# A change to a kernel

A Trainium2 kernel in raw Bass. Each change is traced through the code before it is run; then its result is given, and at the end why.

## The inputs

From the reference program:

~~~python
D_MODEL = 1024
BATCH = 1
SEQ = 256
DEPTH = 2
N_META = 16
M_HEADS = 4
M_DQK = 128
M_DV = D_MODEL // M_HEADS
CHUNK = 64
PAD_FRONT = CHUNK - N_META
CONV_WIDTH = D_MODEL
CONV_K = 3
N_GROUPS = 4
EXP_PER_GROUP = 4
N_EXPERTS = N_GROUPS * EXP_PER_GROUP
TOP_K = 2
D_EXPERT = 256
EPS = 1e-6
F_BIAS = 3.0
QK_W = M_HEADS * M_DQK
V_W = M_HEADS * M_DV
IN_WIDTHS = (QK_W, QK_W, V_W, M_HEADS, M_HEADS, V_W, CONV_WIDTH, CONV_WIDTH, CONV_WIDTH, CONV_WIDTH)
IN_TOTAL = sum(IN_WIDTHS)
kernel_name = 'hybrid_mlstm_shortconv_hmoe'
_drawn_inputs = setup_inputs
def setup_inputs(seed: int = 0) -> dict:
    key = jax.random.key(seed)
    ks = jax.random.split(key, 18)
    def nrm(k, shape, scale):
        return jax.random.normal(k, shape, jnp.float32) * scale
    b_if = jnp.concatenate([nrm(ks[4], (DEPTH, M_HEADS), 0.1),
                            F_BIAS + nrm(ks[5], (DEPTH, M_HEADS), 0.5)], axis=-1)
    return {
        'x': nrm(ks[0], (BATCH, SEQ, D_MODEL), 1.0),
        'meta_tokens': nrm(ks[1], (N_META, D_MODEL), 1.0),
        'norm_mix': 1.0 + nrm(ks[2], (DEPTH, D_MODEL), 0.05),
        'w_in': nrm(ks[3], (DEPTH, D_MODEL, IN_TOTAL), D_MODEL ** -0.5),
        'b_if': b_if,
        'conv_w': nrm(ks[6], (DEPTH, CONV_K, CONV_WIDTH), CONV_K ** -0.5),
        'mh_gain': 1.0 + nrm(ks[7], (DEPTH, V_W), 0.05),
        'w_out': nrm(ks[8], (DEPTH, D_MODEL, D_MODEL), D_MODEL ** -0.5),
        'norm_ffn': 1.0 + nrm(ks[9], (DEPTH, D_MODEL), 0.05),
        'w_group': nrm(ks[10], (DEPTH, D_MODEL, N_GROUPS), D_MODEL ** -0.5),
        'b_group': nrm(ks[11], (DEPTH, N_GROUPS), 0.01),
        'w_router': nrm(ks[12], (DEPTH, D_MODEL, N_EXPERTS), D_MODEL ** -0.5),
        'b_router': nrm(ks[13], (DEPTH, N_EXPERTS), 0.01),
        'w_gate': nrm(ks[14], (DEPTH, N_EXPERTS, D_MODEL, D_EXPERT), D_MODEL ** -0.5),
        'w_up': nrm(ks[15], (DEPTH, N_EXPERTS, D_MODEL, D_EXPERT), D_MODEL ** -0.5),
        'w_down': nrm(ks[16], (DEPTH, N_EXPERTS, D_EXPERT, D_MODEL), D_EXPERT ** -0.5),
        'norm_final': 1.0 + nrm(ks[17], (D_MODEL,), 0.05),
    }
def setup_inputs(seed=0):
    import zlib
    import numpy as np
    out = dict(_drawn_inputs(seed))
    spreads = {}
    factors = {'b_router': 2.761}
    for name, (base, spread) in spreads.items():
        noise = np.random.default_rng([zlib.crc32(name.encode()), seed]).standard_normal(out[name].shape)
        drawn = base * np.exp(spread * noise) if base else spread * noise
        out[name] = jnp.asarray(drawn.astype(out[name].dtype))
    for name, factor in factors.items():
        out[name] = (out[name] * factor).astype(out[name].dtype)
    return out
~~~

## The kernel

This version passes the check below. Parts that the changes do not touch are left out, as marked.

~~~python
from contextlib import ExitStack
import concourse.bass as bass
from concourse import mybir
F32 = mybir.dt.float32
F16 = mybir.dt.float16
BF16 = mybir.dt.bfloat16
ALU = mybir.AluOpType
ACT = mybir.ActivationFunctionType
AX = mybir.AxisListType
P = 128
DEPTH = 2
D = 1024
KT = D // P
N_META = 16
SEQ = 256
T = N_META + SEQ
HEADS = 4
DV = D // HEADS
EPS = 1e-6
CONV_K = 3
N_GROUPS, PER_GROUP = 4, 4
EXPERTS = N_GROUPS * PER_GROUP
D_EXPERT = 256
FT = D_EXPERT // P
W_SCALE = 64.0
UNSCALE = 1.0 / W_SCALE
FAR = 1e30
TT = 3
TP = TT * P
T_START = [0, P, 2 * P]
T_SIZE = [P, P, T - 2 * P]
R_START = [0, P, T - P]
CAUSAL_AT = [0, T, T + (T - P)]
CAUSAL_W = [T, T - P, T - 2 * P]
CAUSAL = sum(CAUSAL_W)
Q, K, V0, GM0, CX0, CC0, CB0, GC0, PER_HEAD = 0, 1, 2, 4, 6, 8, 10, 12, 14
DENSE = HEADS * PER_HEAD + KT
RING = 7
SLOTS = 64
PAIRS = EXPERTS // 2
QUADS = EXPERTS // 4
KP = KT // 2
GU_TILES = 2 * KP
PER_PAIR = GU_TILES + 2 * FT
MOE = PAIRS * PER_PAIR
C_MIX = 0
C_FFN = C_MIX + KT
C_GAIN = C_FFN + KT
C_CONV = C_GAIN + KT
C_GATE = C_CONV + CONV_K * KT
C_ROUTE = C_GATE + KT * 2 * HEADS
N_ROUTE = N_GROUPS + EXPERTS
C_BIF = C_ROUTE + KT * N_ROUTE
C_BROUTE = C_BIF + 1
C_ALL = C_BROUTE + N_ROUTE
F_ROW = 32
GROWS = F_ROW + HEADS
OPEN = 1
class Chain:
    def __init__(self, eng, sem, base, total):
        self.eng, self.sem, self.base, self.total, self.n = eng, sem, base, total, 0
    def step(self, ins):
        ins.then_inc(self.sem, 1)
        self.n += 1
    def settle(self):
        self.eng.wait_ge(self.sem, self.base + self.n)
    def end(self):
        assert self.n == self.total, (self.sem, self.n, self.total)
def ring_use(l, use, slot):
    return l * ((DENSE - slot + RING - 1) // RING) + use
def build(nc, h_in, params, norm_final, dense_w, moe_w, out):
    with ExitStack() as ctx:
        def sb(name, shape, dt=F32):
            return ctx.enter_context(nc.sbuf_tensor(name, shape, dt))
        def pb(name, shape, dt=F32):
            return ctx.enter_context(nc.psum_tensor(name, shape, dt))
        def sem(name):
            return ctx.enter_context(nc.semaphore(name))
# ... lines 79 to 84 left out
        rstd = sb("rstd", [P, T])
# ... lines 86 to 121 left out
        lg = sb("lg", [P, TT, N_ROUTE])
        rt = sb("rt", [P, 12, TT, EXPERTS])
        small = sb("small", [P, 24, TT])
        iota_e = sb("iota_e", [P, TT, 4])
        gate_n = sb("gate_n", [P, TT, EXPERTS])
        sel = sb("sel", [P, TT, EXPERTS], F16)
        pos1 = sb("pos1", [P, TT, EXPERTS])
        place = sb("place", [P, SLOTS])
        before = sb("before", [P, P], F16)
        one_h = sb("one_h", [P, P], F16)
        ident_h = sb("ident_h", [P, P], F16)
        fresh = sb("fresh", [P, TT])
        xn_hi = sb("xn_hi", [P, TT, D], F16)
        xn_lo = sb("xn_lo", [P, TT, D], F16)
        pick = sb("pick", [P, TT, 4 * SLOTS], F16)
        gate_q = sb("gate_q", [P, 2, TT, 4], F16)
        slot_gate = sb("slot_gate", [P, 2])
        back = sb("back", [P, 2, T], F16)
        xg = x_parts[:, :, :, :].rearrange("p a k t -> p (a k t)").bitcast(F32)[:, 0:KT * 4 * SLOTS]\
            .rearrange("p (k s) -> p k s", k=KT)
        sg = sig_m[:, :, :].rearrange("p a t -> p (a t)")[:, 0:2 * D_EXPERT].rearrange("p (a f) -> p a f", a=2)
        hid = sig_c[:, :, :].rearrange("p a t -> p (a t)")[:, 0:2 * D_EXPERT].rearrange("p (a f) -> p a f", a=2)
        hid_t = scratch[:, 0:2 * FT * P].rearrange("p (a f s) -> p a f s", a=2, f=FT)
        ys_hi = y_hi[:, :, :].rearrange("p k t -> p (k t)")[:, 0:2 * D].rearrange("p (a d) -> p a d", a=2)
        ys_lo = y_lo[:, :, :].rearrange("p k t -> p (k t)")[:, 0:2 * D].rearrange("p (a d) -> p a d", a=2)
# ... lines 147 to 150 left out
        misc = pb("misc", [P, 512])
        misc_h = misc[:, :].bitcast(F16)
        BACK_AT = 64
# ... lines 154 to 157 left out
        padded = sem("padded")
        raw_landed = [sem(f"raw_landed{i}") for i in range(RING)]
        hi_done = sem("hi_done")
        lo_done = sem("lo_done")
        tiles_done = sem("tiles_done")
        m_landed = [sem(f"m_landed{i}") for i in range(PER_PAIR)]
        gu_done = sem("gu_done")
        down_done = sem("down_done")
        prep_done = sem("prep_done")
        sq_ready = sem("sq_ready")
        ms_ready = sem("ms_ready")
        std_ready = sem("std_ready")
# ... lines 170 to 208 left out
        route_step = sem("route_step")
        exp_in_ready = sem("exp_in_ready")
        exp_ready = sem("exp_ready")
        xn_turned = sem("xn_turned")
        xn_hi_ready = sem("xn_hi_ready")
        xn_lo_ready = sem("xn_lo_ready")
        sel_ready = sem("sel_ready")
        pos_ps = sem("pos_ps")
        pos_ready = sem("pos_ready")
        gate_q_ready = sem("gate_q_ready")
        pick_ready_q = sem("pick_ready_q")
        gathered = sem("gathered")
        xg_ready = sem("xg_ready")
        slots_ps = sem("slots_ps")
        slot_gate_ready = sem("slot_gate_ready")
        back_ready = sem("back_ready")
        sg_ready = sem("sg_ready")
        silu_ready = sem("silu_ready")
        hid_ready = sem("hid_ready")
        hid_turned = sem("hid_turned")
        hid_t_ready = sem("hid_t_ready")
        ys_hi_ready = sem("ys_hi_ready")
        ys_lo_ready = sem("ys_lo_ready")
        combined = sem("combined")
        h_added = sem("h_added")
        out_stored = sem("out_stored")
        wide = [num[:, 0, :], num[:, 1, :], num[:, 2, :], acc[0][:, :], acc[1][:, :], b_s[:, :]]
        def y_ps(p, dh):
            return num[:, dh, :] if p == 0 else acc[dh][:, :]
        block = ctx.enter_context(nc.Block())
        N_CONST = 11
        @block.sync
        def _(sp):
            sp.dma_start(h_t[:, :, :], h_in).then_inc(h_loaded, 16)
            sp.dma_start(prm_all[:, :, :], params).then_inc(prm_loaded, 16)
            sp.dma_start(fin_gain[:, :], norm_final).then_inc(prm_loaded, 16)
            def load_dense(l, n, slot):
                sp.wait_ge(lo_done, l * DENSE + n + 1)
                sp.dma_start(raw[:, slot, :], dense_w[l, n]).then_inc(raw_landed[slot], 16)
            def load_pair(l, pair, number):
                for i in range(PER_PAIR):
                    if i < GU_TILES:
                        sp.wait_ge(gu_done, number * KP + i // 2 + 1)
                    else:
                        sp.wait_ge(down_done, number * FT + (i - GU_TILES) // 2 + 1)
                    sp.dma_start(m_raw[:, i, :], moe_w[l, pair * PER_PAIR + i]).then_inc(m_landed[i], 16)
            with sp.Fori(0, DEPTH) as l:
                for n in range(RING):
                    load_dense(l, n, n)
                load_pair(l, 0, l * PAIRS)
                with sp.Fori(0, HEADS) as h:
                    for i in range(PER_HEAD):
                        load_dense(l, RING + h * PER_HEAD + i, i % RING)
                load_dense(l, DENSE - 1, (DENSE - 1) % RING)
                with sp.Fori(1, PAIRS) as pair:
                    load_pair(l, pair, l * PAIRS + pair)
            for k in range(KT):
                sp.wait_ge(x_ready, 2 * DEPTH * KT + k + 1)
                sp.dma_start(out[:, k, :], norm_buf[:, k, N_META:]).then_inc(out_stored, 16)
            sp.wait_ge(out_stored, 16 * KT)
        @block.gpsimd
        def _(pool):
            pool.memset(ones[:, :], 1.0).then_inc(consts, 1)
            pool.memset(ident[:, :], 0.0).then_inc(zeroed, 1)
            pool.memset(ahead[:, :], 0.0).then_inc(zeroed, 1)
            pool.wait_ge(zeroed, 2)
            pool.affine_select(out=ident[:, :], in_=ident[:, :], compare_op=ALU.not_equal, fill=1.0,
                               base=0, pattern=[[-1, P]], channel_multiplier=1).then_inc(consts, 1)
            pool.wait_ge(consts, 2)
            pool.tensor_copy(ident_b[:, :], ident[:, :]).then_inc(consts, 1)
            for at, w in zip(CAUSAL_AT, CAUSAL_W):
                pool.affine_select(out=ahead[:, at:at + w], in_=ahead[:, at:at + w], compare_op=ALU.is_ge,
                                   fill=FAR, base=0, pattern=[[1, w]], channel_multiplier=-1).then_inc(consts, 1)
            pool.memset(eps[:, :], EPS).then_inc(consts, 1)
            pool.memset(half[:, :], -0.5).then_inc(consts, 1)
            pool.tensor_copy(ident_h[:, :], ident[:, :]).then_inc(consts, 1)
            pool.memset(one_h[:, :], 1.0).then_inc(zeroed, 1)
            pool.memset(fresh[:, :], 1.0).then_inc(zeroed, 1)
            pool.wait_ge(zeroed, 4)
            pool.affine_select(out=before[:, :], in_=one_h[:, :], compare_op=ALU.is_ge, fill=0.0,
                               base=-1, pattern=[[1, P]], channel_multiplier=-1).then_inc(consts, 1)
            pool.affine_select(out=fresh[:, TT - 1:TT], in_=fresh[:, TT - 1:TT], compare_op=ALU.is_ge, fill=0.0,
                               base=-(P - T_SIZE[TT - 1]), pattern=[[0, 1]], channel_multiplier=1)\
                .then_inc(consts, 1)
            with pool.Fori(0, DEPTH) as l:
                with pool.Fori(0, HEADS) as h:
                    hd = l * HEADS + h
                    pool.wait_ge(var_ready, hd + 1)
                    pool.tensor_tensor(stat[:, 4, :], stat[:, 3, :], half[:, :], ALU.pow).then_inc(pow_ready, 1)
        @block.scalar
        def _(act):
            def hi_dense(l, n, slot, use):
                act.wait_ge(raw_landed[slot], (ring_use(l, use, slot) + 1) * 16)
                act.wait_ge(tiles_done, l * DENSE + n + 1)
                act.activation(w_hi[:, slot, :], raw[:, slot, :], ACT.Copy, scale=W_SCALE).then_inc(hi_done, 1)
            def norm(i):
                for k in range(KT):
                    act.activation(norm_buf[:, k, :], h_t[:, k, :], ACT.Square).then_inc(sq_ready, 1)
                act.wait_ge(ms_ready, i + 1)
                act.activation(rstd[:, :], misc[:, 0:T], ACT.Sqrt, bias=eps[:, 0:1], scale=1.0 / D)\
                   .then_inc(std_ready, 1)
            def norm_hi(l):
                for k in range(KT):
                    act.wait_ge(x_ready, 2 * l * KT + k + 1)
                    act.activation(x_hi[:, k, :], norm_buf[:, k, :], ACT.Copy).then_inc(x_hi_ready, 1)
            act.wait_ge(h_loaded, 16)
            act.wait_ge(consts, N_CONST)
            with act.Fori(0, DEPTH) as l:
                for n in range(3):
                    hi_dense(l, n, n, 0)
                act.wait_ge(h_added, OPEN + l * QUADS * KT)
                norm(l * 2)
                norm_hi(l)
                act.wait_ge(f_abs_ready, l + 1)
                act.activation(f_exp, f_abs, ACT.Exp, scale=-1.0)\
                   .then_inc(f_exp_ready, 1)
                act.wait_ge(f_exp_ready, l + 1)
                act.activation(f_log, f_exp, ACT.Ln, bias=1.0)\
                   .then_inc(f_log_ready, 1)
                act.wait_ge(m_row_ready, l + 1)
# ... lines 329 to 337 left out
                with act.Fori(0, HEADS) as h:
                    hd = l * HEADS + h
                    tile0 = l * DENSE + h * PER_HEAD
                    for i in range(PER_HEAD):
# ... lines 342 to 357 left out
                        if i in (GM0, GM0 + 1, CX0, CX0 + 1, GC0, GC0 + 1):
                            act.wait_ge(tiles_done, RING + tile0 + i + 1)
                            if i == GM0:
                                act.wait_ge(ym_ready, OPEN + hd * 2)
                            if i == GC0:
                                act.wait_ge(y_ready, OPEN + hd)
                            dst, func, ready = {GM0: (sig_m, ACT.Sigmoid, sig_m_ready), CX0: (cx, ACT.Copy, cx_ready),
                                                GC0: (sig_c, ACT.Sigmoid, sig_c_ready)}[i - i % 2]
# ... lines 366 to 372 left out
                norm(l * 2 + 1)
                for t in range(TT):
                    for half_d in range(2):
                        i = t * 2 + half_d
                        act.wait_ge(xn_turned, l * 2 * TT + i + 1)
                        act.activation(xn_hi[:, t, half_d * 512:(half_d + 1) * 512], wide[i][:, :], ACT.Copy)\
                           .then_inc(xn_hi_ready, 1)
                act.wait_ge(exp_in_ready, l + 1)
                act.activation(small[:, 8:13, :], small[:, 0:5, :], ACT.Exp).then_inc(exp_ready, 1)
                with act.Fori(0, QUADS) as q:
                    qd = l * QUADS + q
                    for kp in range(KP):
                        act.wait_ge(gathered, qd * KP + kp + 1)
                        act.activation(xg[:, 2 * kp:2 * kp + 2, :],
                                       [b_s, b_t][kp % 2][:, :].rearrange("p (k s) -> p k s", k=2), ACT.Copy)\
                           .then_inc(xg_ready, 1)
                    for p in range(2):
                        pr = qd * 2 + p
                        act.wait_ge(gu_done, KP + (pr + 1) * KP)
                        act.activation(sg[:, p, :], acc[p][:, 0:D_EXPERT], ACT.Sigmoid).then_inc(sg_ready, 1)
                    for p in range(2):
                        pr = qd * 2 + p
                        act.wait_ge(hid_turned, pr + 1)
                        act.activation(hid_t[:, p, :, :],
                                       [b_s, b_t][p][:, 0:FT * P].rearrange("p (f s) -> p f s", f=FT), ACT.Copy)\
                           .then_inc(hid_t_ready, 1)
                    act.wait_ge(combined, OPEN + qd * KT)
                    for p in range(2):
                        pr = qd * 2 + p
                        act.wait_ge(down_done, FT + (pr + 1) * FT)
                        for dh in range(2):
                            act.activation(ys_hi[:, p, dh * 512:(dh + 1) * 512], y_ps(p, dh), ACT.Copy)\
                               .then_inc(ys_hi_ready, 1)
            act.wait_ge(h_added, OPEN + DEPTH * QUADS * KT)
            norm(2 * DEPTH)
        PREP, GATE, HEAD, ROUTE = 5, 9, 14, 34
        @block.vector
        def _(dve):
            init = Chain(dve, padded, 0, 11)
            init.step(dve.memset(k_t[:, :], 0.0))
            init.step(dve.memset(v_t[:, :, :], 0.0))
            init.step(dve.memset(s_w[:, :, :], 0.0))
            init.step(dve.memset(v_n[:, :, DV:DV + 1], 1.0))
            init.step(dve.memset(u[:, :, 0:CONV_K - 1], 0.0))
            init.step(dve.memset(a_floor[:, :], 1.0))
            init.step(dve.memset(one_row[:, :], 1.0))
            init.step(dve.memset(gate_hi[:, :, :], 0.0))
            init.step(dve.memset(gate_lo[:, :, :], 0.0))
            init.step(dve.memset(place[:, :], 1.0))
            init.settle()
            init.step(dve.tensor_tensor_scan(place[:, :], place[:, :], place[:, :], 0.0, ALU.mult, ALU.add))
            init.end()
            dve.memset(rstd[0:1, 0:1], 0.0).then_inc(lo_done, RING)
            dve.memset(rstd[0:1, 1:2], 0.0).then_inc(tiles_done, RING)
            dve.memset(rstd[0:1, 2:3], 0.0).then_inc(gu_done, KP)
            dve.memset(rstd[0:1, 3:4], 0.0).then_inc(down_done, FT)
            for n, s in enumerate((ym_ready, sig_c_ready, hm_ready, y_ready, h_added, combined, back_ready,
                                   ys_lo_ready)):
                dve.memset(rstd[0:1, 4 + n:5 + n], 0.0).then_inc(s, OPEN)
            for e in range(4):
                dve.memset(iota_e[:, :, e:e + 1], float(e)).then_inc(padded, 1)
            dve.wait_ge(padded, 11 + 4)
            dve.wait_ge(prm_loaded, 32)
            dve.wait_ge(consts, N_CONST)
            dve.wait_ge(h_loaded, 16)
            def lo_dense(l, n, slot):
                dve.wait_ge(hi_done, l * DENSE + n + 1)
                dve.scalar_tensor_tensor(w_lo[:, slot, :], raw[:, slot, :], W_SCALE, w_hi[:, slot, :],
                                         ALU.mult, ALU.subtract).then_inc(lo_done, 1)
            def norm(i, gain, l=None):
                dve.wait_ge(std_ready, i + 1)
                dve.reciprocal(rstd[:, :], rstd[:, :]).then_inc(rstd_ready, 1)
                dve.wait_ge(rstd_ready, i + 1)
                def low(k):
                    dve.wait_ge(x_hi_ready, l * KT + k + 1)
                    dve.tensor_tensor(x_lo[:, k, :], norm_buf[:, k, :], x_hi[:, k, :], ALU.subtract)\
                       .then_inc(x_lo_ready, 1)
                for k in range(KT):
                    dve.scalar_tensor_tensor(norm_buf[:, k, :], h_t[:, k, :], gain[:, k:k + 1], rstd[:, :],
                                             ALU.mult, ALU.mult).then_inc(x_ready, 1)
                    if l is not None and k:
                        low(k - 1)
                if l is not None:
                    low(KT - 1)
            with dve.Fori(0, DEPTH) as l:
                prep = Chain(dve, prep_done, l * PREP, PREP)
                prep.step(dve.tensor_scalar(prm[:, :], prm_all[:, l, :], 1.0, None, ALU.mult))
                prep.settle()
                gw = prm[:, C_GATE:C_ROUTE].rearrange("p (k g) -> p k g", k=KT)
                for g, row in ((0, 0), (HEADS, F_ROW)):
                    prep.step(dve.tensor_scalar(gate_hi[:, :, row:row + HEADS], gw[:, :, g:g + HEADS], W_SCALE, None,
                                                ALU.mult))
                prep.settle()
                for g, row in ((0, 0), (HEADS, F_ROW)):
                    prep.step(dve.scalar_tensor_tensor(gate_lo[:, :, row:row + HEADS], gw[:, :, g:g + HEADS], W_SCALE,
# ... lines 468 to 492 left out
                g.settle()
                dve.tensor_tensor(m_row, f_sum, g_max, ALU.add).then_inc(m_row_ready, 1)
                for s in range(TT):
                    at, w = CAUSAL_AT[s], CAUSAL_W[s]
# ... lines 497 to 505 left out
                with dve.Fori(0, HEADS) as h:
# ... lines 507 to 509 left out
                    for i in range(PER_HEAD):
# ... lines 511 to 513 left out
                        if i in (Q, K, V0, V0 + 1, CC0, CC0 + 1, CB0, CB0 + 1):
                            dve.wait_ge(tiles_done, RING + tile0 + i + 1)
                        if i in (Q, K, V0, V0 + 1):
                            dst = {Q: q_t[:, :], K: k_t[:, 0:T], V0: v_t[:, 0, 0:T], V0 + 1: v_t[:, 1, 0:T]}[i]
                            dve.tensor_scalar(dst, b, UNSCALE, None, ALU.mult).then_inc(qkv_ready, 1)
                        if i == GM0 + 1:
                            dve.wait_ge(scores_ready, hd + 1)
# ... lines 521 to 564 left out
                        if i == GC0:
                            dve.wait_ge(hm_turned, hd + 1)
                            dve.wait_ge(sig_m_ready, (hd + 1) * 2)
                            for v, bank in enumerate((b_s, b_t)):
                                dve.scalar_tensor_tensor(ym[:, v, :], bank[:, 0:T],
                                                         prm[:, bass.ds(C_GAIN + h * 2 + v, 1)],
                                                         sig_m[:, v, :], ALU.mult, ALU.mult).then_inc(ym_ready, 1)
                    dve.wait_ge(sig_c_ready, OPEN + (hd + 1) * 2)
                    dve.wait_ge(cb_read, (hd + 1) * 2)
                    c.step(dve.tensor_tensor(cv[:, :, :], cv[:, :, :], sig_c[:, :, :], ALU.mult))
                    c.settle()
                    dve.wait_ge(ym_ready, OPEN + (hd + 1) * 2)
                    c.step(dve.tensor_tensor(ym[:, :, :], cv[:, :, :], ym[:, :, :], ALU.add))
                    c.settle()
# ... lines 579 to 583 left out
                for m in range(KT):
                    n = HEADS * PER_HEAD + m
                    if m + 2 < KT:
                        lo_dense(l, n + 2, (n + 2) % RING)
                    dve.wait_ge(tiles_done, RING + l * DENSE + n + 1)
                    dve.scalar_tensor_tensor(h_t[:, m, :], acc[n % 2][:, 0:T], UNSCALE, h_t[:, m, :],
                                             ALU.mult, ALU.add).then_inc(h_mixed, 1)
                dve.wait_ge(h_mixed, (l + 1) * KT)
                norm(l * 2 + 1, prm[:, C_FFN:C_FFN + KT])
                r = Chain(dve, route_step, l * ROUTE, ROUTE)
                def then(ins):
                    r.step(ins)
                    r.settle()
# ... lines 597 to 600 left out
                def quad(i):
                    return rt[:, i, :, 0:4]
                def col(i):
                    return small[:, i, :]
                def first_max(values, best, pick, tmp, idx):
                    then(dve.tensor_reduce(col(best), values, AX.X, ALU.max))
                    then(dve.tensor_tensor(tmp, values, col(best).unsqueeze(2).broadcast_to([P, TT, 4]), ALU.is_equal))
                    then(dve.scalar_tensor_tensor(tmp, tmp, -8.0, iota_e[:, :, :], ALU.mult, ALU.add))
                    then(dve.tensor_reduce(col(idx), tmp, AX.X, ALU.min))
                    then(dve.tensor_scalar(col(idx), col(idx), 8.0, None, ALU.add))
                    then(dve.tensor_tensor(pick, iota_e[:, :, :], col(idx).unsqueeze(2).broadcast_to([P, TT, 4]),
                                           ALU.is_equal))
# ... lines 613 to 629 left out
                dve.wait_ge(exp_ready, l + 1)
                then(dve.tensor_reduce(col(20), small[:, 8:12, :].rearrange("p g t -> p t g"), AX.X, ALU.add))
                then(dve.tensor_scalar(col(21), col(12), 1.0, None, ALU.add))
                then(dve.tensor_tensor(col(20), col(20), col(21), ALU.mult))
                then(dve.reciprocal(col(22), col(20)))
                then(dve.tensor_tensor(col(23), col(22), col(12), ALU.mult))
                then(dve.tensor_tensor(quad(8), quad(4), col(22).unsqueeze(2).broadcast_to([P, TT, 4]), ALU.mult))
                then(dve.tensor_tensor(quad(9), quad(7), col(23).unsqueeze(2).broadcast_to([P, TT, 4]), ALU.mult))
                then(dve.tensor_tensor(quad(8), quad(8), quad(9), ALU.add))
                then(dve.tensor_tensor(gate_n[:, :, :].rearrange("p t (g e) -> p t g e", g=N_GROUPS), group,
                                       quad(8).unsqueeze(2).broadcast_to([P, TT, N_GROUPS, PER_GROUP]), ALU.mult))
                for i, bank in enumerate(wide):
                    dve.wait_ge(xn_hi_ready, l * 2 * TT + i + 1)
                    cols = slice(i % 2 * 512, (i % 2 + 1) * 512)
                    dve.tensor_tensor(xn_lo[:, i // 2, cols], bank, xn_hi[:, i // 2, cols], ALU.subtract)\
                       .then_inc(xn_lo_ready, 1)
                dve.wait_ge(pos_ps, l + 1)
                dve.scalar_tensor_tensor(pos1[:, :, :], misc[:, 0:TT * EXPERTS].rearrange("p (t e) -> p t e", t=TT),
                                         1.0, sel[:, :, :], ALU.add, ALU.mult).then_inc(pos_ready, 1)
                r.end()
                with dve.Fori(0, QUADS) as q:
                    qd = l * QUADS + q
                    four = bass.ds(q * 4, 4)
                    dve.wait_ge(pos_ready, l + 1)
                    dve.tensor_tensor(pick[:, :, :].rearrange("p t (e s) -> p t e s", e=4),
                                      place[:, :].unsqueeze(1).unsqueeze(1).broadcast_to([P, TT, 4, SLOTS]),
                                      pos1[:, :, four].unsqueeze(3).broadcast_to([P, TT, 4, SLOTS]), ALU.is_equal)\
                       .then_inc(pick_ready_q, 1)
                    dve.tensor_scalar(gate_q[:, 0, :, :], gate_n[:, :, four], 1.0, None, ALU.mult)\
                       .then_inc(gate_q_ready, 1)
                    dve.wait_ge(gate_q_ready, qd * 2 + 1)
                    dve.tensor_tensor(gate_q[:, 1, :, :], gate_n[:, :, four], gate_q[:, 0, :, :], ALU.subtract)\
                       .then_inc(gate_q_ready, 1)
                    dve.wait_ge(slots_ps, qd + 1)
                    for e in range(2):
                        rows = slice(e * SLOTS, (e + 1) * SLOTS)
# ... lines 666 to 668 left out
                    dve.tensor_copy(back[:, :, :],
                                    misc_h[:, BACK_AT:BACK_AT + 2 * T].rearrange("p (a t) -> p a t", a=2))\
                       .then_inc(back_ready, 1)
                    dve.wait_ge(slot_gate_ready, (qd + 1) * 2)
                    for p in range(2):
                        pr = qd * 2 + p
# ... lines 675 to 677 left out
                        dve.wait_ge(silu_ready, pr + 1)
                        dve.scalar_tensor_tensor(hid[:, p, :], acc[p][:, D_EXPERT:], slot_gate[:, p:p + 1],
                                                 sg[:, p, :], ALU.mult, ALU.mult).then_inc(hid_ready, 1)
                    for p in range(2):
                        for dh in range(2):
                            cols = slice(dh * 512, (dh + 1) * 512)
                            dve.wait_ge(ys_hi_ready, qd * 4 + p * 2 + dh + 1)
                            dve.tensor_tensor(ys_lo[:, p, cols], y_ps(p, dh), ys_hi[:, p, cols], ALU.subtract)\
                               .then_inc(ys_lo_ready, 1)
                    for m in range(KT):
                        dve.wait_ge(combined, OPEN + qd * KT + m + 1)
                        dve.tensor_tensor(h_t[:, m, :], [num[:, 2, :], b_s, b_t][m % 3][:, 0:T], h_t[:, m, :], ALU.add)\
                           .then_inc(h_added, 1)
                    dve.wait_ge(h_added, OPEN + (qd + 1) * KT)
            norm(2 * DEPTH, fin_gain)
        @block.tensor
        def _(pe):
            pe.wait_ge(consts, N_CONST)
            pe.wait_ge(padded, 11 + 4)
            def mean_square(i):
                for k in range(KT):
                    pe.wait_ge(sq_ready, i * KT + k + 1)
                    mm = pe.matmul(misc[:, 0:T], ones[:, :], norm_buf[:, k, :], start=(k == 0), stop=(k == KT - 1))
                mm.then_inc(ms_ready, 1)
            def three(dst, hi, lo, rhi, rlo, first, last):
                pe.matmul(dst, hi, rhi, start=first, stop=False)
                pe.matmul(dst, hi, rlo, start=False, stop=False)
                return pe.matmul(dst, lo, rhi, start=False, stop=last)
            def dense(l, n, slot, bank, rhi, rlo):
                pe.wait_ge(lo_done, RING + l * DENSE + n + 1)
                for k in range(KT):
                    cols = slice(k * P, (k + 1) * P)
                    mm = three(acc[bank][:, 0:T], w_hi[:, slot, cols], w_lo[:, slot, cols], rhi[:, k, :], rlo[:, k, :],
                               k == 0, k == KT - 1)
                mm.then_inc(tiles_done, 1)
            with pe.Fori(0, DEPTH) as l:
                mean_square(l * 2)
                pe.wait_ge(prep_done, (l + 1) * PREP)
                pe.wait_ge(std_ready, l * 2 + 1)
                for k in range(KT):
                    pe.wait_ge(x_lo_ready, l * KT + k + 1)
                    mm = three(misc[0:GROWS, 0:T], gate_hi[:, k, :], gate_lo[:, k, :], x_hi[:, k, :], x_lo[:, k, :],
                               k == 0, k == KT - 1)
                mm.then_inc(gates_ready, 1)
                pe.wait_ge(floor_ready, l + 1)
                for t in range(TT):
                    mm = pe.transpose(misc[:, t * P:(t + 1) * P], a_floor[:, t * P:(t + 1) * P], ident[:, :])
                mm.then_inc(a_col_ps, 1)
                for h in range(HEADS):
# ... lines 727 to 733 left out
                with pe.Fori(0, HEADS) as h:
                    hd = l * HEADS + h
                    for i in range(PER_HEAD):
                        prev = (i - 2) % PER_HEAD
                        if i < 2:
                            pe.wait_ge(sig_c_ready, OPEN + hd * 2)
                        elif prev < GM0:
                            pe.wait_ge(qkv_ready, hd * 4 + prev + 1)
# ... lines 742 to 745 left out
                        if i == GM0:
                            pe.wait_ge(qkv_ready, hd * 4 + 4)
                            pe.wait_ge(hm_ready, OPEN + hd * TT)
                            for t in range(TT):
                                for v in range(2):
                                    mm = pe.transpose(num[:, t, v * P:(v + 1) * P], v_t[:, v, t * P:(t + 1) * P],
                                                      ident[:, :])
                            mm.then_inc(v_turned, 1)
                            pe.wait_ge(ym_ready, OPEN + hd * 2)
                            pe.wait_ge(decay_ready, (l + 1) * HEADS * TT)
                            for s in range(TT):
# ... lines 757 to 768 left out
                        if i == CB0 + 1:
                            pe.wait_ge(hm_ready, OPEN + (hd + 1) * TT)
                            for v, bank in enumerate((b_s, b_t)):
                                for t in range(TT):
# ... lines 773 to 775 left out
                            mm.then_inc(hm_turned, 1)
                pe.wait_ge(y_ready, OPEN + (l + 1) * HEADS)
                for m in range(KT):
                    n = HEADS * PER_HEAD + m
                    if m < 2:
                        pe.wait_ge(sig_c_ready, OPEN + (l + 1) * HEADS * 2)
                    else:
                        pe.wait_ge(h_mixed, l * KT + m - 1)
# ... lines 784 to 798 left out
                    for j in range(4):
                        mm = pe.transpose(bank[:, j * P:(j + 1) * P],
                                          norm_buf[:, i % 2 * 4 + j, R_START[i // 2]:R_START[i // 2] + P], ident[:, :])
                    mm.then_inc(xn_turned, 1)
                pe.wait_ge(sel_ready, l + 1)
                for t in range(TT):
                    for s in range(t + 1):
                        mm = pe.matmul(misc[:, t * EXPERTS:(t + 1) * EXPERTS], (before if s == t else one_h)[:, :],
                                       sel[:, s, :], start=(s == 0), stop=(s == t))
                mm.then_inc(pos_ps, 1)
                with pe.Fori(0, QUADS) as q:
                    qd = l * QUADS + q
                    pe.wait_ge(xn_lo_ready, (l + 1) * 2 * TT)
                    pe.wait_ge(pick_ready_q, qd + 1)
                    pe.wait_ge(h_added, OPEN + qd * KT)
                    for k in range(KT):
                        bank = [b_s, b_t][k // 2 % 2]
                        if k % 2 == 0 and k >= 4:
                            pe.wait_ge(xg_ready, qd * KP + k // 2 - 1)
                        for t in range(TT):
                            for part in (xn_hi, xn_lo):
                                mm = pe.matmul(bank[:, k % 2 * 4 * SLOTS:(k % 2 + 1) * 4 * SLOTS],
                                               part[:, t, k * P:(k + 1) * P], pick[:, t, :],
                                               start=(t == 0 and part is xn_hi), stop=(t == TT - 1 and part is xn_lo),
                                               skip_group_check=True)
                        if k % 2:
                            mm.then_inc(gathered, 1)
                    pe.wait_ge(gate_q_ready, (qd + 1) * 2)
                    pe.wait_ge(back_ready, OPEN + qd)
                    for p in range(2):
                        cols = slice(p * 2 * SLOTS, (p + 1) * 2 * SLOTS)
# ... lines 830 to 839 left out
                    mm.then_inc(slots_ps, 1)
                    pe.wait_ge(xg_ready, (qd + 1) * KP)
                    pe.wait_ge(ys_lo_ready, OPEN + qd * 4)
                    for p in range(2):
                        pr = qd * 2 + p
                        for kp in range(KP):
                            for e in range(2):
                                pe.wait_ge(m_landed[kp * 2 + e], (pr + 1) * 16)
                            for k in (2 * kp, 2 * kp + 1):
                                for e in range(2):
                                    at = (p * 2 + e) * SLOTS
                                    mm = pe.matmul(acc[p][e * SLOTS:(e + 1) * SLOTS, :], xg[:, k, at:at + SLOTS],
                                                   m_raw[:, kp * 2 + e, k % 2 * 512:(k % 2 + 1) * 512],
                                                   start=(k == 0), stop=(k == KT - 1))
                            mm.then_inc(gu_done, 1)
                    for p in range(2):
                        pr = qd * 2 + p
# ... lines 857 to 861 left out
                    for p in range(2):
                        pr = qd * 2 + p
                        pe.wait_ge(hid_t_ready, pr + 1)
                        for f in range(FT):
                            for e in range(2):
                                pe.wait_ge(m_landed[GU_TILES + f * 2 + e], (pr + 1) * 16)
                            for dh in range(2):
                                for e in range(2):
                                    rows = slice(e * SLOTS, (e + 1) * SLOTS)
                                    mm = pe.matmul(y_ps(p, dh)[rows, :], hid_t[:, p, f, rows],
                                                   m_raw[:, GU_TILES + f * 2 + e, dh * 512:(dh + 1) * 512],
                                                   start=(f == 0), stop=(f == FT - 1), skip_group_check=True)
                            mm.then_inc(down_done, 1)
                    pe.wait_ge(back_ready, OPEN + qd + 1)
                    pe.wait_ge(ys_lo_ready, OPEN + (qd + 1) * 4)
                    for m in range(KT):
                        if m >= 3:
                            pe.wait_ge(h_added, OPEN + qd * KT + m - 2)
                        for p in range(2):
                            for part in (ys_hi, ys_lo):
# ... lines 882 to 889 left out
    def columns(v):
        return np.moveaxis(v.reshape(*v.shape[:-1], -1, P), -1, -2)
    h_in = columns(np.moveaxis(np.concatenate([meta_tokens, x[0]], axis=0), 0, 0))
    h_in = np.transpose(h_in, (1, 2, 0))
    def tiles(w):
        w = w.reshape(DEPTH, KT, P, -1, P)
        return np.transpose(w, (0, 3, 2, 1, 4))
# ... lines 897 to 911 left out
    def rows(w):
        return np.transpose(w.reshape(DEPTH, KT, P, -1), (0, 2, 1, 3)).reshape(DEPTH, P, -1)
# ... lines 914 to 925 left out
def kernel(**inputs):
# ... lines 927 to 932 left out
    args = [nc.dram_tensor(name, a.shape, F32, kind="ExternalInput").ap() for name, a in arrays.items()]
    args.append(nc.dram_tensor("out_t", (P, KT, SEQ), F32, kind="ExternalOutput").ap())
# ... lines 935 to 939 left out
~~~

## The check

Each version is built for the chip and then run in the instruction-level simulator with its race detector on. The run must end, and the outputs must be finite and agree with the reference within bounds. A version can fail by a data race, a semaphore race, a deadlock, NaN or inf, wrong values, a read of memory that it has not written, or a refusal by the build. The simulator fills memory that was never written with NaN and refuses most reads of bytes that still belong to an earlier tile.

## Change 1, to the kernel above

~~~diff
--- before.py
+++ after.py
@@ -39,6 +39,7 @@
 SLOTS = 64
 PAIRS = EXPERTS // 2
 QUADS = EXPERTS // 4
+ROUNDS = (T + SLOTS - 1) // SLOTS
 KP = KT // 2
 GU_TILES = 2 * KP
 PER_PAIR = GU_TILES + 2 * FT
@@ -130,6 +131,12 @@
         before = sb("before", [P, P], F16)
         one_h = sb("one_h", [P, P], F16)
         ident_h = sb("ident_h", [P, P], F16)
+        limits = sb("limits", [P, ROUNDS])
+        busiest = sb("busiest", [P, 1])
+        needed = sb("needed", [P, ROUNDS])
+        rounds_n = sb("rounds_n", [P, 1])
+        rounds_f = sb("rounds_f", [P, 1])
+        rounds_at = sb("rounds_at", [P, DEPTH + 1], mybir.dt.int32)
         fresh = sb("fresh", [P, TT])
         xn_hi = sb("xn_hi", [P, TT, D], F16)
         xn_lo = sb("xn_lo", [P, TT, D], F16)
@@ -215,6 +222,7 @@
         sel_ready = sem("sel_ready")
         pos_ps = sem("pos_ps")
         pos_ready = sem("pos_ready")
+        rounds_ready = sem("rounds_ready")
         gate_q_ready = sem("gate_q_ready")
         pick_ready_q = sem("pick_ready_q")
         gathered = sem("gathered")
@@ -235,6 +243,9 @@
         wide = [num[:, 0, :], num[:, 1, :], num[:, 2, :], acc[0][:, :], acc[1][:, :], b_s[:, :]]
         def y_ps(p, dh):
             return num[:, dh, :] if p == 0 else acc[dh][:, :]
+        def rounds_before(eng, l):
+            eng.wait_ge(rounds_ready, OPEN + l)
+            return eng.value_load(rounds_at[0:1, bass.ds(l, 1)], min_val=0, max_val=DEPTH * ROUNDS)
         block = ctx.enter_context(nc.Block())
         N_CONST = 11
         @block.sync
@@ -253,15 +264,21 @@
                         sp.wait_ge(down_done, number * FT + (i - GU_TILES) // 2 + 1)
                     sp.dma_start(m_raw[:, i, :], moe_w[l, pair * PER_PAIR + i]).then_inc(m_landed[i], 16)
             with sp.Fori(0, DEPTH) as l:
+                first = rounds_before(sp, l)
                 for n in range(RING):
                     load_dense(l, n, n)
-                load_pair(l, 0, l * PAIRS)
+                load_pair(l, 0, first * PAIRS)
                 with sp.Fori(0, HEADS) as h:
                     for i in range(PER_HEAD):
                         load_dense(l, RING + h * PER_HEAD + i, i % RING)
                 load_dense(l, DENSE - 1, (DENSE - 1) % RING)
                 with sp.Fori(1, PAIRS) as pair:
-                    load_pair(l, pair, l * PAIRS + pair)
+                    load_pair(l, pair, first * PAIRS + pair)
+                last = rounds_before(sp, l + 1)
+                with sp.If(last > first + 1):
+                    with sp.Fori(first + 1, last) as rd:
+                        with sp.Fori(0, PAIRS) as pair:
+                            load_pair(l, pair, rd * PAIRS + pair)
             for k in range(KT):
                 sp.wait_ge(x_ready, 2 * DEPTH * KT + k + 1)
                 sp.dma_start(out[:, k, :], norm_buf[:, k, N_META:]).then_inc(out_stored, 16)
@@ -314,9 +331,10 @@
             act.wait_ge(h_loaded, 16)
             act.wait_ge(consts, N_CONST)
             with act.Fori(0, DEPTH) as l:
+                first = rounds_before(act, l)
                 for n in range(3):
                     hi_dense(l, n, n, 0)
-                act.wait_ge(h_added, OPEN + l * QUADS * KT)
+                act.wait_ge(h_added, OPEN + first * QUADS * KT)
                 norm(l * 2)
                 norm_hi(l)
                 act.wait_ge(f_abs_ready, l + 1)
@@ -379,8 +397,9 @@
                            .then_inc(xn_hi_ready, 1)
                 act.wait_ge(exp_in_ready, l + 1)
                 act.activation(small[:, 8:13, :], small[:, 0:5, :], ACT.Exp).then_inc(exp_ready, 1)
-                with act.Fori(0, QUADS) as q:
-                    qd = l * QUADS + q
+                last = rounds_before(act, l + 1)
+                with act.Fori(first, last) as rd, act.Fori(0, QUADS) as q:
+                    qd = rd * QUADS + q
                     for kp in range(KP):
                         act.wait_ge(gathered, qd * KP + kp + 1)
                         act.activation(xg[:, 2 * kp:2 * kp + 2, :],
@@ -403,9 +422,9 @@
                         for dh in range(2):
                             act.activation(ys_hi[:, p, dh * 512:(dh + 1) * 512], y_ps(p, dh), ACT.Copy)\
                                .then_inc(ys_hi_ready, 1)
-            act.wait_ge(h_added, OPEN + DEPTH * QUADS * KT)
+            act.wait_ge(h_added, OPEN + rounds_before(act, DEPTH) * QUADS * KT)
             norm(2 * DEPTH)
-        PREP, GATE, HEAD, ROUTE = 5, 9, 14, 34
+        PREP, GATE, HEAD, ROUTE = 5, 9, 14, 38
         @block.vector
         def _(dve):
             init = Chain(dve, padded, 0, 11)
@@ -422,6 +441,10 @@
             init.settle()
             init.step(dve.tensor_tensor_scan(place[:, :], place[:, :], place[:, :], 0.0, ALU.mult, ALU.add))
             init.end()
+            for b in range(ROUNDS):
+                dve.memset(limits[:, b:b + 1], float(b * SLOTS) if b else -1.0).then_inc(padded, 1)
+            dve.memset(rounds_f[:, :], 0.0).then_inc(padded, 1)
+            dve.memset(rounds_at[:, :], 0).then_inc(rounds_ready, OPEN)
             dve.memset(rstd[0:1, 0:1], 0.0).then_inc(lo_done, RING)
             dve.memset(rstd[0:1, 1:2], 0.0).then_inc(tiles_done, RING)
             dve.memset(rstd[0:1, 2:3], 0.0).then_inc(gu_done, KP)
@@ -431,7 +454,7 @@
                 dve.memset(rstd[0:1, 4 + n:5 + n], 0.0).then_inc(s, OPEN)
             for e in range(4):
                 dve.memset(iota_e[:, :, e:e + 1], float(e)).then_inc(padded, 1)
-            dve.wait_ge(padded, 11 + 4)
+            dve.wait_ge(padded, 11 + 4 + ROUNDS + 1)
             dve.wait_ge(prm_loaded, 32)
             dve.wait_ge(consts, N_CONST)
             dve.wait_ge(h_loaded, 16)
@@ -455,6 +478,7 @@
                 if l is not None:
                     low(KT - 1)
             with dve.Fori(0, DEPTH) as l:
+                first = rounds_before(dve, l)
                 prep = Chain(dve, prep_done, l * PREP, PREP)
                 prep.step(dve.tensor_scalar(prm[:, :], prm_all[:, l, :], 1.0, None, ALU.mult))
                 prep.settle()
@@ -646,11 +670,18 @@
                 dve.wait_ge(pos_ps, l + 1)
                 dve.scalar_tensor_tensor(pos1[:, :, :], misc[:, 0:TT * EXPERTS].rearrange("p (t e) -> p t e", t=TT),
                                          1.0, sel[:, :, :], ALU.add, ALU.mult).then_inc(pos_ready, 1)
+                then(dve.tensor_reduce(busiest[:, :], misc[:, TT * EXPERTS:(TT + 1) * EXPERTS], AX.X, ALU.max))
+                then(dve.tensor_tensor(needed[:, :], limits[:, :], busiest[:, :].broadcast_to([P, ROUNDS]), ALU.is_lt))
+                then(dve.tensor_reduce(rounds_n[:, :], needed[:, :], AX.X, ALU.add))
+                then(dve.tensor_tensor(rounds_f[:, :], rounds_f[:, :], rounds_n[:, :], ALU.add))
+                dve.tensor_scalar(rounds_at[:, bass.ds(l + 1, 1)], rounds_f[:, :], 1.0, None, ALU.mult)\
+                   .then_inc(rounds_ready, 1)
                 r.end()
-                with dve.Fori(0, QUADS) as q:
-                    qd = l * QUADS + q
+                last = rounds_before(dve, l + 1)
+                with dve.Fori(first, last) as rd, dve.Fori(0, QUADS) as q:
+                    qd = rd * QUADS + q
                     four = bass.ds(q * 4, 4)
-                    dve.wait_ge(pos_ready, l + 1)
+                    dve.wait_ge(pos_ready, l + 1 + rd)
                     dve.tensor_tensor(pick[:, :, :].rearrange("p t (e s) -> p t e s", e=4),
                                       place[:, :].unsqueeze(1).unsqueeze(1).broadcast_to([P, TT, 4, SLOTS]),
                                       pos1[:, :, four].unsqueeze(3).broadcast_to([P, TT, 4, SLOTS]), ALU.is_equal)\
@@ -689,6 +720,9 @@
                         dve.tensor_tensor(h_t[:, m, :], [num[:, 2, :], b_s, b_t][m % 3][:, 0:T], h_t[:, m, :], ALU.add)\
                            .then_inc(h_added, 1)
                     dve.wait_ge(h_added, OPEN + (qd + 1) * KT)
+                    with dve.If(q == QUADS - 1):
+                        dve.tensor_scalar(pos1[:, :, :], pos1[:, :, :], float(-SLOTS), None, ALU.add)\
+                           .then_inc(pos_ready, 1)
             norm(2 * DEPTH, fin_gain)
         @block.tensor
         def _(pe):
@@ -711,6 +745,7 @@
                                k == 0, k == KT - 1)
                 mm.then_inc(tiles_done, 1)
             with pe.Fori(0, DEPTH) as l:
+                first = rounds_before(pe, l)
                 mean_square(l * 2)
                 pe.wait_ge(prep_done, (l + 1) * PREP)
                 pe.wait_ge(std_ready, l * 2 + 1)
@@ -805,9 +840,13 @@
                     for s in range(t + 1):
                         mm = pe.matmul(misc[:, t * EXPERTS:(t + 1) * EXPERTS], (before if s == t else one_h)[:, :],
                                        sel[:, s, :], start=(s == 0), stop=(s == t))
+                for s in range(TT):
+                    mm = pe.matmul(misc[:, TT * EXPERTS:(TT + 1) * EXPERTS], one_h[:, :], sel[:, s, :],
+                                   start=(s == 0), stop=(s == TT - 1))
                 mm.then_inc(pos_ps, 1)
-                with pe.Fori(0, QUADS) as q:
-                    qd = l * QUADS + q
+                last = rounds_before(pe, l + 1)
+                with pe.Fori(first, last) as rd, pe.Fori(0, QUADS) as q:
+                    qd = rd * QUADS + q
                     pe.wait_ge(xn_lo_ready, (l + 1) * 2 * TT)
                     pe.wait_ge(pick_ready_q, qd + 1)
                     pe.wait_ge(h_added, OPEN + qd * KT)
~~~

### Trace

1. The hunks, in order.
- `ROUNDS = (T + SLOTS - 1) // SLOTS`, which is (272+63)//64 = 5.
- Six SBUF tiles: `limits`, `busiest`, `needed`, `rounds_n`, `rounds_f`, `rounds_at` (int32, 3 columns).
- Semaphore `rounds_ready`; helper `rounds_before`, a wait and a `value_load` of `rounds_at[0:1, l]`.
- SP: pair numbers from `first`, and an `If` with extra rounds of `load_pair`.
- ACT: `first`, `last`, loop over `rd`, and two `h_added` thresholds.
- `ROUTE` 34 to 38.
- DVE start: five `limits` memsets and one of `rounds_f` on `padded`, one of `rounds_at` on `rounds_ready`; its own wait becomes `11 + 4 + ROUNDS + 1`.
- DVE routing: reduce of `misc[:, 48:64]`, comparison, sum, running total, `rounds_at[l+1]`; loop over `rd`; `pos1` lowered by 64 after each round.
- PE: `first`, three matmuls into `misc[:, 48:64]`, loop over `rd`.

2. Are the number of rounds and the counter right? `limits` holds -1, 64, 128, 192, 256. With busiest 0 only -1 is below, so 1 round; 64 gives 1; 65 gives 2; 272 gives 5. `rounds_f` starts at 0 and accumulates, so `rounds_at` is 0, R0, R0+R1, at most 10 = `DEPTH * ROUNDS`. The four `then` calls bring ROUTE from 34 to 38, and each settles before the next reads. The closing line is `.then_inc(rounds_ready, 1)` on the write that the readers wait for with `OPEN + l`.

3. Does the new count collide in PSUM `misc`? TT*EXPERTS = 48, so it takes fp32 columns 48 to 63 of the bank, after the pos groups. The pos groups are finished one by one, so `start=True`, which clears bits and not data as the Trainium skill's PSUM page has it, loses nothing. All three count matmuls precede `mm.then_inc(pos_ps, 1)`, and DVE reads after `dve.wait_ge(pos_ps, l + 1)`. BACK_AT = 64 in halves is fp32 column 32, which overlaps, but the quad work on PE waits for `pick_ready_q`, issued on DVE after the reduce has settled. That closes it.

4. Does `pos_ready` count through the rounds? Layer 0, rd 0 needs 1, given by the pos1 write. With R0 = 2, rd 1 needs 2, given by the `q == QUADS - 1` update. Layer 1, rd 2 needs 1+1+2 = 4: two updates and two layer writes are exactly 4. Unselected entries go 0, -64, -128, never 1..64; an entry 65 becomes 1. The pick that read pos1 precedes the update through `h_added`. Closed.

5. Do the pair numbers agree? SP uses `first * PAIRS + pair`, then `rd * PAIRS + pair` for rd = first+1 up to last-1. PE waits `(pr + 1) * 16` with pr = (rd*4+q)*2+p, so rd = 1 starts at pr = 8 = 1*PAIRS. `gu_done` and `down_done` thresholds follow the same number. ACT's final wait is OPEN + total*4*8, the number of `h_added` increments. These agree; PE's and DVE's lines that are left out may hold further thresholds and cannot be judged.

6. Who counts on `padded`? DVE now gives: 11 from `init`, 5 from `limits` (16), 1 from `rounds_f` (17), then the `rstd` memsets on other semaphores, then 4 from `iota_e` (21). DVE's own wait is 21 and covers all. PE still has `pe.wait_ge(padded, 11 + 4)`, that is 15. Before, 15 was the last `iota_e` memset, behind every `rstd` memset on the in-order queue. Now 15 is reached at the fourth `limits` memset, ahead of all of the `rstd` memsets. Does anything depend on that?

7. PE's own first reads: `gate_hi`, `gate_lo`, `a_floor`, `v_t` are all set within the first 11, so 15 still covers them. What of `rstd`? DVE writes `rstd[0:1, 0:1]` to `rstd[0:1, 3:4]`, then columns 4 to 11 for `ym_ready`, `sig_c_ready`, `hm_ready`, `y_ready`, `h_added`, `combined`, `back_ready`, `ys_lo_ready`. Thus `h_added` is released by column 8, and columns 9, 10 and 11 are written after it.

8. ACT writes all of `rstd` in `norm(0)`: `act.activation(rstd[:, :], misc[:, 0:T], ACT.Sqrt, ...)`. Its earlier waits: `h_loaded` 16 (DMA), `consts` (GPSIMD), `rounds_ready` 1 (DVE before the rstd memsets), `raw_landed[0..2]` (DMA behind `lo_done`, column 0), `tiles_done` 3 (column 1), `h_added` 1 (column 8), and `ms_ready` 1. None of the first six covers columns 9 to 11.

9. Does `ms_ready` cover them? It comes from PE's `mean_square(0)`, behind `consts`, `padded` 15, `rounds_ready` 1 and `sq_ready` 1 to 8. `sq_ready` is ACT's own, `rounds_ready` and `padded` 15 both come before the rstd memsets. Previously `padded` 15 carried the completion of columns 9 to 11 through PE to ACT; that path is now gone. DVE's wait for 21 holds only DVE. So the memsets of `rstd[0:1, 9:12]` on DVE and ACT's Sqrt write of the same bytes have no order between them: write against write on two engines. The Trainium skill's architecture page says the engines run in parallel and synchronize only through semaphores.

10. Would the values survive? The DMAs of `h_t` and weights and eight Squares are likely to take far longer than three tiny memsets, so the numbers would probably be right. The race is about the missing order, and that is there on every schedule.

11. Remaining places. `value_load` reads one int32 at partition 0 that the memset or tensor_scalar has written, behind its semaphore. `rounds_at[l+1]` is a different column from the one other engines may still read. Each of the new tiles is at most 20 bytes of payload per partition, so space is not a question. The second-layer pos1 write follows the last update on the same DVE queue, with many later DVE instructions already waited for through `prep` and `route_step`.

12. Weighing: the rounds, slot counts and DMA numbering hold together. The stale `11 + 4` in PE removes the only order between the last three `rstd` memsets and ACT's first Sqrt. The forecast is a data race on `rstd`, reported by the race detector at the first norm; no deadlock or wrong value is met before it.

Verdict before the run: it fails with a data race (chance of passing: 10 in 100).

### Result

The version failed with a data race.

~~~text
RaceCondition: Single-core race (core 0)
WRITE(rstd) without proper synchronization with prior op WRITE(rstd) which is DVE instruction #28, but this WRITE is only synchronized with DVE instructions through #27.
Prior Instruction I-1413 : DVE Memset out=[dt.float32@rstd_set+9:[[272, 1], [1, 1]]] mode=Const constant=0  update:S[combined]++1
Current Instruction I-901 : ACT Activation wait:S[ms_ready]>=R[Activation_tmp_898] out=[dt.float32@rstd_set:[[272, 128], [1, 272]]] in=[dt.float32@misc_set:[[512, 128], [1, 272]], dt.float32@eps_set:[[1, 128], [1, 1]], 0.0009765625, 0] func=ActivationFunctionType.Sqrt  update:S[std_ready]++1
~~~

## Trying a fix

Steps 6 to 9 found this fault. DVE instruction #28 is the `combined` memset of `rstd` column 9; ACT's Sqrt I-901, behind `ms_ready`, is ordered only through #27, the `h_added` memset. PE's `padded` wait must again cover the `iota_e` memsets: 21, not 15.

~~~diff
--- before.py
+++ after.py
@@ -728,5 +728,5 @@
         def _(pe):
             pe.wait_ge(consts, N_CONST)
-            pe.wait_ge(padded, 11 + 4)
+            pe.wait_ge(padded, 11 + 4 + ROUNDS + 1)
             def mean_square(i):
                 for k in range(KT):
~~~

The 21st `padded` increment is the last `iota_e` memset, behind every `rstd` memset on DVE's queue, so PE's `ms_ready` carries columns 9 to 11 to ACT's Sqrt. All 21 increments come without help from PE, so no deadlock is added. The remaining risk is a fault the first norm hid: the round loops, the `If` blocks, or left-out thresholds. The printed counts agree, so a pass is likely. Chance of passing: 85 in 100.

The patched version passed the check.

The pass confirms that the patch cures the fault: PE's wait again comes behind every `rstd` memset. The patched version was not run on a chip. "must again cover the `iota_e` memsets: 21" asks too much: 18, met at the first of them, already lies behind column 11. A wait on ACT before `norm` for `padded` at 18 or more, up to 21, would also do. The pass does not show how many extra rounds ran.

## Why change 1 failed

The deciding rule, from the message and the Trainium skill's architecture page, is that engines are ordered only by semaphores. Before the change, PE's 15 was the last `iota_e` memset, after all twelve scratch memsets, and `ms_ready` passed that order to ACT. On a chip the memsets come soon after column 8 and Sqrt waits behind DMA, Squares and matmuls, so harm looks improbable, but nothing excludes it (not run).

The trace in hindsight. The forecast of a data race on `rstd` was right, and steps 6 to 9 decided it, down to the columns and to ACT's wait on `ms_ready`. Step 5 left thresholds on left-out lines unjudged; the patched version passed without a change to them, so none failed on these inputs. Step 10's guess that the values would survive the race stays untested, since the failing run stopped at the first norm and the patched version has no such race. The trace named no second fault, and none showed.

To carry over. When increments are added to a semaphore whose waits use a total, recheck every engine's wait on it: where the new increments come before the old last one, a wait left at the old total can be met earlier, and memory written between the old and new point loses its order unless another wait gives it.
